# A change to a kernel

A Trainium2 kernel in raw Bass. Each change is traced through the code before it is run; then its result is given, and at the end why.

## The inputs

From the reference program:

~~~python
D_MODEL = 1024
BATCH = 1
SEQ = 1024
DEPTH = 1
CHUNK = 64
N_META = 16
Q_BLOCK = 128
NEG_INF = -1e30
RMS_EPS = 1e-6
ROPE_BASE = 10000.0
MLA_HEADS = 8
MLA_Q_LORA = 256
MLA_KV_LORA = 128
MLA_NOPE = 64
MLA_ROPE = 32
MLA_V = 64
DSA_HEADS = 8
DSA_HEAD_DIM = 64
IDX_HEADS = 8
IDX_DIM = 64
K_SEL_MAX = 256
REL_BUCKETS = 32
REL_MAX_DIST = 128
N_GROUPS = 4
EXPERTS_PER_GROUP = 8
N_EXPERTS = N_GROUPS * EXPERTS_PER_GROUP
TOP_K_EXPERTS = 2
D_EXPERT = 256
MOE_BLOCK = 128
IN_SPLITS = (
    MLA_Q_LORA,
    MLA_KV_LORA,
    MLA_ROPE,
    DSA_HEADS * DSA_HEAD_DIM,
    DSA_HEADS * DSA_HEAD_DIM,
    DSA_HEADS * DSA_HEAD_DIM,
    IDX_HEADS * IDX_DIM,
    IDX_DIM,
    IDX_HEADS,
    D_MODEL,
    D_MODEL,
)
IN_COLS = (MLA_Q_LORA + MLA_KV_LORA + MLA_ROPE + 3 * DSA_HEADS * DSA_HEAD_DIM
           + IDX_HEADS * IDX_DIM + IDX_DIM + IDX_HEADS + 2 * D_MODEL)
kernel_name = "hybrid_mla_dsa_hmoe_chunk_causal"
_drawn_inputs = setup_inputs
def setup_inputs(seed: int = 0) -> dict:
    key = jax.random.key(seed)
    ks = jax.random.split(key, 24)
    f32 = jnp.float32
    nrm = lambda k, shape, fan: jax.random.normal(k, shape, f32) * (fan ** -0.5)
    gain = lambda k, shape: 1.0 + 0.05 * jax.random.normal(k, shape, f32)
    H_A_OUT = MLA_HEADS * MLA_V
    H_B_OUT = DSA_HEADS * DSA_HEAD_DIM
    return {
        "x": jax.random.normal(ks[0], (BATCH, SEQ, D_MODEL), f32),
        "meta_tokens": jax.random.normal(ks[1], (N_META, D_MODEL), f32),
        "norm_mix_g": gain(ks[2], (DEPTH, D_MODEL)),
        "w_in": nrm(ks[3], (DEPTH, D_MODEL, IN_COLS), D_MODEL),
        "mla_cq_norm_g": gain(ks[4], (DEPTH, MLA_Q_LORA)),
        "mla_ckv_norm_g": gain(ks[5], (DEPTH, MLA_KV_LORA)),
        "w_mla_uq": nrm(ks[6], (DEPTH, MLA_Q_LORA, MLA_HEADS * (MLA_NOPE + MLA_ROPE)), MLA_Q_LORA),
        "w_mla_ukv": nrm(ks[7], (DEPTH, MLA_KV_LORA, MLA_HEADS * (MLA_NOPE + MLA_V)), MLA_KV_LORA),
        "w_branch_a": nrm(ks[8], (DEPTH, H_A_OUT, D_MODEL), H_A_OUT),
        "w_branch_b": nrm(ks[9], (DEPTH, H_B_OUT, D_MODEL), H_B_OUT),
        "w_out": nrm(ks[10], (DEPTH, D_MODEL, D_MODEL), D_MODEL),
        "rel_bias": 0.5 * jax.random.normal(ks[11], (REL_BUCKETS, DSA_HEADS), f32),
        "norm_ffn_g": gain(ks[12], (DEPTH, D_MODEL)),
        "w_router_group": nrm(ks[13], (DEPTH, D_MODEL, N_GROUPS), D_MODEL),
        "b_router_group": 0.01 * jax.random.normal(ks[14], (DEPTH, N_GROUPS), f32),
        "w_router_expert": nrm(ks[15], (DEPTH, D_MODEL, N_EXPERTS), D_MODEL),
        "b_router_expert": 0.01 * jax.random.normal(ks[16], (DEPTH, N_EXPERTS), f32),
        "w_exp_gate": nrm(ks[17], (DEPTH, N_EXPERTS, D_MODEL, D_EXPERT), D_MODEL),
        "w_exp_up": nrm(ks[18], (DEPTH, N_EXPERTS, D_MODEL, D_EXPERT), D_MODEL),
        "w_exp_down": nrm(ks[19], (DEPTH, N_EXPERTS, D_EXPERT, D_MODEL), D_EXPERT),
        "norm_final_g": gain(ks[20], (D_MODEL,)),
    }
def setup_inputs(seed=0):
    import zlib
    import numpy as np
    out = dict(_drawn_inputs(seed))
    spreads = {}
    factors = {'mla_cq_norm_g': 3.721,
     'mla_ckv_norm_g': 3.914,
     'b_router_group': 13.826,
     'b_router_expert': 13.754,
     'rel_bias': 3.605}
    for name, (base, spread) in spreads.items():
        noise = np.random.default_rng([zlib.crc32(name.encode()), seed]).standard_normal(out[name].shape)
        drawn = base * np.exp(spread * noise) if base else spread * noise
        out[name] = __import__('jax').numpy.asarray(drawn.astype(out[name].dtype))
    for name, factor in factors.items():
        out[name] = (out[name] * factor).astype(out[name].dtype)
    return out
~~~

## The kernel

This version passes the check below. Parts that the changes do not touch are left out, as marked.

~~~python
from contextlib import ExitStack
import numpy as np
import concourse.bass as bass
from concourse import mybir
ALU = mybir.AluOpType
ACT = mybir.ActivationFunctionType
AX = mybir.AxisListType
F32 = mybir.dt.float32
F32R = mybir.dt.float32r
BF16 = mybir.dt.bfloat16
I32 = mybir.dt.int32
P = 128
D = 1024
T = 1024
META = 16
L = META + T
KT = D // P
NB = T // P
EPS = 1e-6
NEG = -1e30
QL, KVL, ROPE, NOPE, VD = 256, 128, 32, 64, 64
H = 8
HD = 64
QKD = NOPE + ROPE
KSEL = 256
NG, EPG, NE, FE = 4, 8, 32, 256
BUCKETS, MAXD = 32, 128
C_LR, C_QB, C_KB, C_VB, C_QI, C_KI, C_WI, C_GA, C_GB = 0, 416, 928, 1440, 1952, 2464, 2528, 2536, 3560
LR = QL + KVL + ROPE
WID = [META + P * (i + 1) for i in range(NB)]
OFF = [sum(WID[:i]) for i in range(NB + 1)]
THIRD = [(0, 347), (347, 694), (694, L)]
REL = L + P
OVF = 15
NBLK = NE + OVF + 1
# ... lines 36 to 50 left out
    for at, table in ((K_COS, np.cos(ang)), (K_SIN, np.sin(ang))):
# ... lines 52 to 64 left out
def hybrid_layer(nc, a, out):
    ctx = ExitStack()
    with ctx:
        base = (nc.sbuf_base if isinstance(nc.sbuf_base, int) else nc.sbuf_base()) + 31 & ~31
        def at(name, shape, dt, off):
            return nc.alloc_sbuf_tensor_at(name, shape, dt, offset=base + off)
        in_use = []
        def sem(name):
            in_use.append(nc.alloc_semaphore(name=name))
            return in_use[-1]
# ... lines 75 to 90 left out
        ps = ctx.enter_context(nc.psum_tensor("ps", [P, 8, 512], F32))
        flat = ps[:, :, :].rearrange("p b n -> p (b n)")
        gates_d = dram("gates_d", (2 * KT, P, T), F32)
        rel_d = dram("rel_d", (H, P, REL), F32)
        qb_d = dram("qb_d", (4, P, T), F32)
        kb_d = dram("kb_d", (4, P, L), F32)
        vb_d = dram("vb_d", (L, H * HD), F32)
# ... lines 98 to 100 left out
        def keep(name, cols, dt=F32):
            size = (cols * (2 if dt == BF16 else 4) + 31) & ~31
            t = at(name, [P, cols], dt, small[0])
            small[0] += size
            assert small[0] <= R_H
            return t
        R_H, R_Q, R_K, R_V = 12288, 12288 + 33280, 12288 + 33280 + 32768, 12288 + 2 * 33280 + 32768
        R_M = R_V + 18432
        R_S = R_M + 9472
        R_W = R_S + 18944
        R_X = R_W + 33280
        R_END = R_X + 20480
        con = keep("con", K_W)
        identb = keep("identb", P, BF16)
        dmaskb = keep("dmaskb", 64, BF16)
# ... lines 116 to 121 left out
        ss = keep("ss", 18)
        var = keep("var", 18)
        rstd = keep("rstd", 18)
        wi = keep("wi", H * NB)
        cnt = keep("cnt", NB)
        cand = keep("cand", NB, I32)
        rej = keep("rej", NB, I32)
        bitf = keep("bitf", 1)
# ... lines 130 to 137 stand in the diff
        ident = con[:, K_ID:K_ID + P]
        hT = at("hT", [P, KT, L], F32, R_H)
        QTa = at("QTa", [P, H, T], F32, R_Q)
        KTa = at("KTa", [P, H, L], F32, R_K)
        Va = at("Va", [P, 9, H * VD], F32, R_V)
        mask = at("mask", [P, OFF[NB]], BF16, R_M)
        score = at("score", [P, OFF[NB]], F32, R_S)
        wslot = [at(f"wslot{k}", [P, KT, 512], F32, R_W + 16384 * k) for k in range(2)]
        block = nc.Block
# ... lines 147 to 152 left out
        s_con, s_gain, s_x, s_sq, s_nh, s_var, s_rstd, s_xn, s_tr, s_hT, s_cb = map(
            sem, ["s_con", "s_gain", "s_x", "s_sq", "s_nh", "s_var", "s_rstd", "s_xn", "s_tr", "s_hT", "s_cb"])
        s_wqi, s_wki, s_rel, s_relp, s_relc, s_reld = map(
            sem, ["s_wqi", "s_wki", "s_rel", "s_relp", "s_relc", "s_reld"])
        s_xs = [s_x] + [sem(f"s_x{k}") for k in range(1, 4)]
# ... lines 158 to 160 left out
        with block() as blk:
            @blk.sync
            def _(sp):
                for b in range(9):
                    if b >= 4:
                        sp.wait_ge(s_xn, b - 3)
                    src = a["x"][0, P * b:P * (b + 1), :] if b < NB else a["meta_tokens"]
# ... lines 168 to 271 left out
            def _(sp):
                sp.wait_ge(s_ij, 8)
                sp.dma_start(g_raw[0][:, :, :], w_in[:, :, piece_col[0]:piece_col[0] + 256]).then_inc(s_gws[0], 16)
                sp.wait_ge(s_ij, 11)
                sp.dma_start(g_raw[1][:, :, :], w_in[:, :, piece_col[1]:piece_col[1] + 256]).then_inc(s_gws[1], 16)
                sp.wait_ge(s_reld, 16)
# ... lines 278 to 414 left out
        with block() as blk:
# ... lines 416 to 496 left out
            def _(pool):
                for k in range(4, KT):
                    rest_rows(pool, k, s_hp)
                pool.wait_ge(s_wl, 1)
                for p in range(1, NP):
                    rest(pool, p)
            @blk.vector
            def _(dve):
# ... lines 505 to 547 left out
                for i in range(NB):
                    dve.memset(mask[0:64, OFF[i + 1] - 64:OFF[i + 1]], NEG).then_inc(s_fl, 1)
# ... lines 550 to 554 left out
        rtmp = at("rtmp", [P, 4, H, 16], F32, R_W + 26624)
        qtok = [at(f"qtok{k}", [P, H, QKD], F32, R_X + 12352 + 3072 * k) for k in range(2)]
        s_lr, s_lsq, s_lv, s_lrs, s_ln, s_lc, s_lt, s_le, s_ka = map(
            sem, ["s_lr", "s_lsq", "s_lv", "s_lrs", "s_ln", "s_lc", "s_lt", "s_le", "s_ka"])
        s_qp, s_qn, s_qt, s_qea, s_qed, s_kv, s_kva, s_kvd = map(
            sem, ["s_qp", "s_qn", "s_qt", "s_qea", "s_qed", "s_kv", "s_kva", "s_kvd"])
        kv_jobs = [("k", h, n) for h in range(H) for n in range(3)] + [("v", t, 0) for t in range(9)]
# ... lines 562 to 567 stand in the diff
                def transposes(b):
                    r = rows[b]
                    pe.wait_ge(s_ln, b + 1)
                    if b >= 2:
                        pe.wait_ge(s_le, b - 1)
                        pe.wait_ge(s_ka, b - 1)
# ... lines 574 to 576 left out
                    pe.transpose(ps[0:96, 2 + b % 2, 384:384 + r], krx[b % 2][0:r, :],
                                 ident[0:r, 0:r]).then_inc(s_lt, 1)
# ... lines 579 to 643 left out
            def kv_copy(eng, n, done):
                kind, i, part = kv_jobs[n]
                eng.wait_ge(s_kv, n + 1)
                bank = ps[:, 4 + n % 4, :]
                copy = eng.copy if n % 2 == 0 else eng.tensor_copy
                if kind == "k":
                    lo, hi = THIRD[part]
                    copy(KTa[0:NOPE, i, lo:hi], bank[0:NOPE, 0:hi - lo]).then_inc(done, 1)
                else:
                    r = min(P, L - P * i)
                    copy(Va[0:r, i, :], bank[0:r, :]).then_inc(done, 1)
            @blk.scalar
            def _(act):
                for b in range(9):
                    r = rows[b]
                    act.wait_ge(s_lr, b + 1)
                    bank = ps[0:r, b % 2, :]
                    if b:
                        act.wait_ge(s_lsq, 2 * b)
                    if b < NB:
                        act.activation(lrj[0:r, 0:QL], bank[:, 0:QL], ACT.Square,
                                       accum_out=ss[0:r, 2 * b:2 * b + 1]).then_inc(s_lsq, 1)
                    else:
                        act.copy(ss[0:r, 2 * b:2 * b + 1], con[0:r, 0:1]).then_inc(s_lsq, 1)
                    act.activation(lrj[0:r, QL:QL + KVL], bank[:, QL:QL + KVL], ACT.Square,
                                   accum_out=ss[0:r, 2 * b + 1:2 * b + 2]).then_inc(s_lsq, 1)
                    if b >= 1:
                        rope_rows(act, b - 1)
                rope_rows(act, 8)
                for b in range(NB):
                    act.wait_ge(s_qt, b + 1)
                    src = ps[0:QKD, 2 * (b % 2), :].rearrange("p (h n) -> p h n", h=4)
# ... lines 676 to 681 stand in the diff
                    r = rows[b]
                    pool.wait_ge(s_lsq, 2 * (b + 1))
                    for k, n in enumerate((QL, KVL)):
                        pool.tensor_scalar(var[0:r, 2 * b + k:2 * b + k + 1], ss[0:r, 2 * b + k:2 * b + k + 1],
                                           1.0 / n, EPS, ALU.mult, ALU.add).then_inc(s_lv, 1)
# ... lines 687 to 690 left out
            def _(dve):
                chain = [0]
                def link(ins):
                    chain[0] += 1
                    ins.then_inc(s_lc, 1)
# ... lines 696 to 700 left out
                def latents_out(b):
                    r = rows[b]
                    dve.wait_ge(s_lt, b + 1)
                    bank = ps[:, 2 + b % 2, :]
# ... lines 705 to 718 left out
                for b in range(9):
# ... lines 720 to 730 left out
                    kr = bank[:, QL + KVL:LR]
# ... lines 732 to 750 left out
                           qtok[b % 2][:, :, 80:96], c, s, t)
                    linked()
                    dve.sem_inc(s_qn, 1)
                    if b >= 1:
                        q_out(dve, b - 1)
# ... lines 756 to 971 stand in the diff
                pool.wait_ge(s_wb, 32)
        recycle()
        wo = [at(f"wo{k}", [P, KT, 512], F32, (R_V, R_W + 16384)[k]) for k in range(2)]
        wo_rest = [at(f"wo_rest{k}", [P, KT, 512], F32R, (R_V, R_W + 16384)[k]) for k in range(2)]
        wo_lead = [at(f"wo_lead{k}", [P, KT, (512, 256, 256)[k]], F32R, (R_K, R_M, R_S)[k]) for k in range(3)]
        wo_part = [(0, 0, 512), (1, 0, 256), (1, 256, 512)]
        s_ow, s_ol = sem("s_ow"), sem("s_ol")
        def wo_leading(act, n):
            half, lo, hi = wo_part[n]
            act.copy(wo_lead[n][:, :, :], wo[half][:, :, lo:hi]).then_inc(s_ow, 1)
        def wo_remainder(dve, n):
            half, lo, hi = wo_part[n]
            dve.wait_ge(s_ow, n + 1)
            dve.tensor_tensor(wo_rest[half][:, :, lo:hi], wo[half][:, :, lo:hi],
                              wo_lead[n][:, :, :].bitcast(F32), ALU.subtract).then_inc(s_ol, 1)
# ... lines 987 to 989 left out
        s_wo, s_gt, s_bp, s_y1, s_y2, s_y3 = map(
            sem, ["s_wo", "s_gt", "s_bp", "s_y1", "s_y2", "s_y3"])
        s_gts = [s_gt, sem("s_gt1")]
# ... lines 993 to 1019 left out
            def _(act):
                act.wait_ge(s_wo, 32)
                for n in range(2):
                    wo_leading(act, n)
# ... lines 1024 to 1039 left out
            def _(pool):
                for n in range(16):
                    m, part = n // 2, n % 2
                    pool.wait_ge(s_y1, n + 1)
                    pool.wait_ge(s_y2, n + 1)
                    pool.tensor_tensor(yT[:, m, 512 * part:512 * (part + 1)], ytmp[n % 2][:, 0, :],
                                       ytmp[n % 2][:, 1, :], ALU.add).then_inc(s_y3, 1)
# ... lines 1047 to 1126 left out
                def turn(b):
                    act.wait_ge(s_t2, 2 * b + 1)
                    if b >= 2:
                        act.wait_ge(s_rp, b - 1)
                    act.copy(x2T[b % 2][:, 0:4, :], ps[:, 4, :].rearrange("p (k n) -> p k n", k=4)).then_inc(s_t2a, 1)
# ... lines 1132 to 1160 left out
                def turn(b):
                    dve.wait_ge(s_t2, 2 * b + 2)
                    if b >= 2:
                        dve.wait_ge(s_rp, b - 1)
                    dve.tensor_copy(x2T[b % 2][:, 4:8, :],
                                    ps[:, 5, :].rearrange("p (k n) -> p k n", k=4)).then_inc(s_t2d, 1)
# ... lines 1167 to 1248 left out
    top = t("r_top", 2, NB)
    wgt = t("r_wgt", 2, NB)
    OH = t("r_OH", 2, NB, NE)
    both = t("r_both", NB, NE, dt=BF16)
# ... lines 1253 to 1261 left out
    e_of, p_of, b_of, q_of, s_of, blk_of = (t(f"r_{n}_of", N2) for n in "epbqsk")
# ... lines 1263 to 1266 left out
    tokf, hi, emp, tok2 = (t(f"r_tok{k}", NBLK) for k in range(4))
# ... lines 1268 to 1271 left out
    keep = R_H
# ... lines 1273 to 1281 left out
        def _(sp):
            for u in range(U):
                load_expert(sp, wts, u, u)
        @blk.scalar
        def _(act):
            act.wait_ge(s_rx, 1)
            act.activation(e4[:, :, :], e4[:, :, :], ACT.Exp).then_inc(s_rx, 1)
            act.wait_ge(s_rx, 3)
            act.activation(ev[:, :, :], ev[:, :, :], ACT.Exp).then_inc(s_rx, 1)
# ... lines 1291 to 1462 left out
    ident = con[:, K_ID:K_ID + P]
# ... lines 1464 to 1470 left out
        def _(sp):
            with sp.Fori(1, NE // U) as r:
                for u in range(U):
                    sp.wait_ge(S["m_y"], r * U + (u + 1 - U))
                    load_expert(sp, wts, r * U + u, u)
# ... lines 1476 to 1553 left out
            def turn(n, r, u, first, up=True, ahead=True):
                if up:
                    gate_up(pe, n + 1, r + (u + 1) // U, (u + 1) % U, first)
                hidden_T(pe, n, u, first)
                if ahead:
                    xpose(pe, n + 2, r + (u + 2) // U, (u + 2) % U, False)
                down(pe, n, u, first)
# ... lines 1561 to 1672 left out
        def _(sp):
            with any_used(sp), sp.Fori(0, OVF) as b:
                with used(sp, b):
                    e = sp.value_load(ov_e[0:1, bass.ds(b, 1)], min_val=0, max_val=NE - 1)
                    sp.wait_ge(S["o_done"], b + 1)
                    load_expert(sp, wts, e, 0)
# ... lines 1679 to 1726 left out
        def _(act):
            with any_used(act), act.Fori(0, OVF) as b:
                with used(act, b):
                    act.wait_ge(S["o_gu"], b + 1)
                    act.activation(sg[:, :], ps[:, 2, 0:FE], ACT.Sigmoid).then_inc(S["o_sg"], 1)
# ... lines 1732 to 1782 left out
        def _(pool):
            for b in range(NB):
                pool.wait_ge(s_sq, b + 1)
                pool.tensor_scalar(var[:, b:b + 1], ss[:, b:b + 1], 1.0 / D, EPS, ALU.mult, ALU.add).then_inc(s_v, 1)
                pool.wait_ge(s_v, b + 1)
                pool.tensor_tensor(rstd[:, b:b + 1], var[:, b:b + 1], nhalf[:, b:b + 1], ALU.pow).then_inc(s_r, 1)
# ... lines 1789 to 1821 left out
~~~

## The check

Each version is built for the chip and then run in the instruction-level simulator with its race detector on. The run must end, and the outputs must be finite and agree with the reference within bounds. A version can fail by a data race, a semaphore race, a deadlock, NaN or inf, wrong values, a read of memory that it has not written, or a refusal by the build. The simulator fills memory that was never written with NaN and refuses most reads of bytes that still belong to an earlier tile.

## Change 1, to the kernel above

~~~diff
--- before.py
+++ after.py
@@ -130,8 +130,10 @@
         biti = keep("biti", 1, I32)
         need = keep("need", NB)
         negm = keep("negm", 4)
-        den = keep("den", 4)
-        rec = keep("rec", 4)
+        den = keep("den", 16)
+        rec = keep("rec", 16)
+        top = keep("top", 2)
+        otok = [keep(f"otok{k}", 4 * P) for k in range(2)]
         rbias = keep("rbias", 36)
         rl = keep("rl", NB * 36)
         iota = con[:, K_IOTA:K_IOTA + P]
@@ -562,6 +564,11 @@
         cosv = con[:, K_COS:K_COS + 144].rearrange("p (b f) -> p b f", b=9)
         sinv = con[:, K_SIN:K_SIN + 144].rearrange("p (b f) -> p b f", b=9)
         scale_a = float((NOPE + ROPE) ** -0.5)
+        q_lead = [at(f"q_lead{k}", [P, T], F32R, R_H + 4096 * k) for k in range(2)]
+        q_rest = [at(f"q_rest{k}", [P, T], F32R, R_H + 8192 + 4096 * k) for k in range(2)]
+        KH = [at(f"KH{k}", [P, L], F32R, R_H + 16640 + 4160 * k) for k in range(2)]
+        KL = [at(f"KL{k}", [P, L], F32R, R_H + 16640 + 8320 + 4160 * k) for k in range(2)]
+        s_h0 = sem("s_h0")
         with block() as blk:
             @blk.tensor
             def _(pe):
@@ -676,6 +683,14 @@
                     act.mul(QTa[0:QKD, 0:4, P * b:P * (b + 1)], src, scale_a).then_inc(s_qea, 1)
                 for n in range(0, len(kv_jobs), 2):
                     kv_copy(act, n, s_kva)
+                    if n == 4:
+                        act.wait_ge(s_qea, NB)
+                        act.copy(q_lead[0][0:QKD, :], QTa[0:QKD, 0, :]).then_inc(s_h0, 1)
+                    if n == 8:
+                        act.wait_ge(s_ka, 9)
+                        act.wait_ge(s_kva, 2)
+                        act.wait_ge(s_kvd, 1)
+                        act.copy(KH[0][0:QKD, :], KTa[0:QKD, 0, :]).then_inc(s_h0, 1)
             @blk.gpsimd
             def _(pool):
                 for b in range(9):
@@ -756,216 +771,361 @@
                 q_out(dve, NB - 1)
                 for n in range(1, len(kv_jobs), 2):
                     kv_copy(dve, n, s_kvd)
-        pexp = [at(f"pexp{k}", [P, 1152], F32, R_X + 4608 * k) for k in range(2)]
-        pT = [at(f"pT{k}", [P, 9, P], F32, R_X + 9216 + 4608 * k) for k in range(2)]
-        otok = [at(f"otok{k}", [P, P], F32, R_X + 18432 + 512 * k) for k in range(4)]
-        sbias = [at(f"sbias{k}", [P, L], F32, R_W + 16384 + 4160 * k) for k in range(2)]
-        NST = 2 * NB * (H // 2)
-        st = [(j, i, u) for j in range(H // 2) for q in range(NB // 2) for u in range(2) for i in (q, NB - 1 - q)]
-        sbank = [0, 2]
-        def finished(n):
-            return n // 4 * 2 + n % 4 - 2 if 0 <= n < NST and n % 4 >= 2 else None
-        turns, of_step = [], []
-        for n in range(NST + 2):
-            of_step.append(len(turns))
-            if finished(n - 2) is not None:
-                turns.append(("o", n - 2, 0))
-            if n < NST:
-                turns += [("p", n, g) for g in range((st[n][1] + 5) // 4)]
-        of_step.append(len(turns))
-        last_p = {n: k for k, (kind, n, _) in enumerate(turns) if kind == "p"}
-        def attention(tag, q_of, k_of, v, o_out, sparse, tbias, loads):
-            (s_qk, s_mx, s_ml, s_ex, s_t, s_ea, s_ed, s_pv, s_rc, s_on, s_z) = map(
-                sem, [tag + x for x in ("qk", "mx", "ml", "ex", "t", "ea", "ed", "pv", "rc", "on", "z")])
-            def copied(eng, k):
-                eng.wait_ge(s_ea, k // 2 + 1)
-                if k:
-                    eng.wait_ge(s_ed, (k + 1) // 2)
-            with block() as blk:
-                @blk.sync
-                def _(sp):
-                    for dst, src, done, pairs in loads:
-                        if pairs:
-                            sp.wait_ge(s_qk, 2 * NB * pairs)
-                        sp.dma_start(dst, src).then_inc(done, 16)
-                @blk.tensor
-                def _(pe):
-                    def qk(n):
-                        j, i, u = st[n]
-                        if n >= 2:
-                            pe.wait_ge(s_mx if sparse else s_ex, n - 1)
-                        o, w = sbank[n % 2] * 512, WID[i]
-                        for c in range(0, w, 512):
-                            m = min(512, w - c)
-                            dst = flat[:, o + c:o + c + m]
-                            if sparse:
-                                pe.matmul(dst, identb[:, :], mask[:, OFF[i] + c:OFF[i] + c + m],
-                                          start=True, stop=False)
-                                mm = pe.matmul(dst, q_of(j, i, u), k_of(j, u, c, m), start=False, stop=True)
-                            else:
-                                lo = max(c, w - 64)
-                                tail = lo < c + m
-                                mm = pe.matmul(dst, q_of(j, i, u), k_of(j, u, c, m), start=True,
-                                               stop=not tail)
-                                if tail:
-                                    mm = pe.matmul(flat[:, o + lo:o + c + m], identb[:, :],
-                                                   dmaskb[:, lo - (w - 64):c + m - (w - 64)],
-                                                   start=False, stop=True)
-                        mm.then_inc(s_qk, 1)
-                    def turn(k):
-                        kind, n, g = turns[k]
-                        if kind == "p":
-                            pe.wait_ge(s_ex, n + 1)
-                        else:
-                            pe.wait_ge(s_on, n + 1)
-                        if k >= 2:
-                            pe.wait_ge(s_ea if k % 2 == 0 else s_ed, k // 2)
-                        bank = ps[:, 5 + k % 2, :]
-                        if kind == "p":
-                            for t in range(4 * g, min(4 * g + 4, st[n][1] + 2)):
-                                mm = pe.transpose(bank[:, P * (t % 4):P * (t % 4 + 1)],
-                                                  pexp[n % 2][:, P * t:P * (t + 1)], ident)
-                        else:
-                            mm = pe.transpose(bank[:, 0:P], otok[finished(n) % 4][:, :], ident)
-                        mm.then_inc(s_t, 1)
-                    def pv(n):
-                        j, i, u = st[n]
-                        if sparse and n == 0:
-                            pe.wait_ge(s_vb, 32)
-                        copied(pe, last_p[n])
-                        if n >= 1:
-                            pe.wait_ge(s_on, n)
-                        h = 2 * j + u
-                        for t in range(i + 2):
-                            r = P if t <= i else META
-                            mm = pe.matmul(ps[:, 7, 0:VD], pT[n % 2][0:r, t, :],
-                                           v[0:r, t, VD * h:VD * (h + 1)], start=(t == 0), stop=(t == i + 1))
-                        mm.then_inc(s_pv, 1)
-                    pe.wait_ge(s_z, 2)
-                    if sparse:
-                        pe.wait_ge(s_qb, 16)
-                        pe.wait_ge(s_kb, 16)
-                    qk(0)
-                    for n in range(NST + 2):
-                        if n + 1 < NST:
-                            qk(n + 1)
-                        mine = range(of_step[n], of_step[n + 1])
-                        for k in mine[:2]:
-                            turn(k)
-                        if 1 <= n <= NST:
-                            pv(n - 1)
-                        for k in mine[2:]:
-                            turn(k)
-                def copies(eng, n, parity, late=False):
-                    mine = range(of_step[n], of_step[n + 1])
-                    for k in mine[2:] if late else mine[:2]:
-                        if k % 2 != parity:
-                            continue
-                        kind, m, g = turns[k]
-                        eng.wait_ge(s_t, k + 1)
-                        copy = eng.copy if parity == 0 else eng.tensor_copy
-                        bank = ps[:, 5 + k % 2, :]
-                        if kind == "p":
-                            if m >= 2:
-                                eng.wait_ge(s_pv, m - 1)
-                            c = min(4, st[m][1] + 2 - 4 * g)
-                            ins = copy(pT[m % 2][:, 4 * g:4 * g + c, :],
-                                       bank[:, 0:P * c].rearrange("p (t q) -> p t q", t=c))
-                        else:
-                            j, i, _u = st[m]
-                            ins = copy(o_out[:, j, P * i:P * (i + 1)], bank[:, 0:P])
-                        ins.then_inc(s_ea if parity == 0 else s_ed, 1)
-                @blk.scalar
-                def _(act):
-                    def exp(n):
-                        i = st[n][1]
-                        act.wait_ge(s_ml, n + 1)
-                        if n >= 2:
-                            act.wait_ge(s_t, last_p[n - 2] + 1)
-                        if n >= 4:
-                            act.wait_ge(s_rc, n - 3)
-                        o, w = sbank[n % 2] * 512, WID[i]
-                        src = sbias[n % 2][:, 0:w] if sparse else flat[:, o:o + w]
-                        act.activation(pexp[n % 2][:, 0:w], src, ACT.Exp, bias=negm[:, n % 4:n % 4 + 1],
-                                       scale=1.0, accum_out=den[:, n % 4:n % 4 + 1]).then_inc(s_ex, 1)
-                    act.wait_ge(s_z, 2)
-                    exp(0)
-                    for n in range(NST + 2):
-                        copies(act, n, 0)
-                        if n + 1 < NST:
-                            exp(n + 1)
-                        copies(act, n, 0, late=True)
-                @blk.vector
-                def _(dve):
-                    def row_max(n):
-                        j, i, u = st[n]
-                        dve.wait_ge(s_qk, n + 1)
-                        o, w = sbank[n % 2] * 512, WID[i]
-                        if n >= 4:
-                            dve.wait_ge(s_ex, n - 3)
-                        if sparse:
-                            h = 2 * j + u
-                            if n >= 2:
-                                dve.wait_ge(s_ex, n - 1)
-                                dve.wait_ge(s_ml, n - 1)
-                            dve.wait_ge(s_tb[h], 16)
-                            c = P * (NB - 1 - i)
-                            dve.tensor_tensor_reduce(sbias[n % 2][:, 0:w], flat[:, o:o + w],
-                                                     tbias[:, h, c:c + w], 1.0, -3.0e38, ALU.add,
-                                                     ALU.max, rec[:, n % 2:n % 2 + 1]).then_inc(s_mx, 1)
-                            dve.wait_ge(s_mx, n + 1)
-                            dve.tensor_scalar(negm[:, n % 4:n % 4 + 1], rec[:, n % 2:n % 2 + 1], -1.0, None,
-                                              ALU.mult).then_inc(s_ml, 1)
-                        else:
-                            dve.tensor_reduce(negm[:, n % 4:n % 4 + 1], flat[:, o:o + w], AX.X, ALU.max,
-                                              negate=True).then_inc(s_ml, 1)
-                    def norm(n):
-                        dve.wait_ge(s_ex, n + 1)
-                        if n >= 2:
-                            dve.wait_ge(s_on, n - 1)
-                        dve.reciprocal(rec[:, 2 + n % 2:3 + n % 2], den[:, n % 4:n % 4 + 1]).then_inc(s_rc, 1)
-                        dve.wait_ge(s_rc, n + 1)
-                        dve.wait_ge(s_pv, n + 1)
-                        slot = n // 4 * 2 % 4 + n % 2
-                        before = n - n % 4 - 8 + n % 2 + 2
-                        if before >= 0:
-                            dve.wait_ge(s_t, turns.index(("o", before, 0)) + 1)
-                        u = st[n][2]
-                        dve.tensor_scalar(otok[slot][:, VD * u:VD * (u + 1)], ps[:, 7, 0:VD],
-                                          rec[:, 2 + n % 2:3 + n % 2], None, ALU.mult).then_inc(s_on, 1)
-                    for k in range(2):
-                        dve.memset(pexp[k][:, :], 0.0).then_inc(s_z, 1)
-                    row_max(0)
-                    for n in range(NST + 2):
-                        if n + 1 < NST:
-                            row_max(n + 1)
-                        copies(dve, n, 1)
-                        copies(dve, n, 1, late=True)
-                        if 1 <= n <= NST:
-                            norm(n - 1)
+                    if n == 7:
+                        dve.wait_ge(s_h0, 1)
+                        dve.tensor_tensor(q_rest[0][0:QKD, :], QTa[0:QKD, 0, :], q_lead[0][0:QKD, :].bitcast(F32),
+                                          ALU.subtract).then_inc(s_h0, 1)
+                    if n == 13:
+                        dve.wait_ge(s_h0, 3)
+                        dve.tensor_tensor(KL[0][0:QKD, :], KTa[0:QKD, 0, :], KH[0][0:QKD, :].bitcast(F32),
+                                          ALU.subtract).then_inc(s_h0, 1)
+        VS = [at(f"VS{k}", [P, 9, 2 * VD], F32R, R_W + 16384 + 7168 + 4608 * k) for k in range(2)]
+        px_lo = [at(f"px{i}", [P, P * (i + 2)], F32, R_W + 16384 + 512 * ((0, 2, 5, 9)[i])) for i in range(4)]
+        px_hi = [[at(f"px{nm}{i}", [P, P * (i + 2)], F32, home + 512 * (0, 6, 13, 21)[i - 4]) for i in range(4, NB)]
+                 for nm, home in (("a", R_S), ("b", R_H))]
+        RING = 4
+        pH = [at(f"pH{k}", [P, 512], F32R, R_X + 4096 * k) for k in range(RING)]
+        pL = [at(f"pL{k}", [P, 512], F32R, R_X + 4096 * k + 2048) for k in range(RING)]
+        oT = [at(f"oT{k}", [P, 512], F32, R_X + 4096 * RING + 2048 * k) for k in range(2)]
+        otmp = [at(f"otmp{k}", [P, 4, VD], F32, R_S + 16384 + 1024 * k) for k in range(2)]
         OaT = at("OaT", [P, 4, T], F32, R_W)
         ObT = at("ObT", [P, 4, T], F32, R_S)
-        QbT = at("QbT", [P, 4, T], F32, R_Q)
-        KbT = at("KbT", [P, 4, L], F32, R_K)
-        Vb = at("Vb", [P, 9, H * HD], F32, R_V)
-        tbias = at("tbias", [P, H, L], F32, R_H)
-        s_qb, s_kb, s_vb = sem("s_qb"), sem("s_kb"), sem("s_vb")
-        s_tb = [sem(f"s_tb{h}") for h in range(H)]
+        KR = [at(f"KR{k}", [P, L], F32, R_K + 4160 * k) for k in range(2)]
+        QR = [at(f"QR{k}", [P, T], F32, R_K + 8320 + 4096 * k) for k in range(2)]
+        QS = [at(f"QS{k}", [P, T], F32R, R_Q + 4096 * k) for k in range(2)]
+        sbias = [at(f"sbias{k}", [P, L], F32, R_V + 4160 * k) for k in range(2)]
+        tb = [at(f"tb{k}", [P, L], F32, (R_Q + 8192, R_V + 8320)[k]) for k in range(2)]
+        VR = [at(f"VR{k}", [P, 9, HD], F32, (R_Q + 12352, R_V + 12480)[k]) for k in range(2)]
+        wbr = [at(f"wbr{k}", [P, 4, D], F32, (R_Q + 16384, R_K + 16640)[k]) for k in range(2)]
+        s_qr, s_kr, s_vd, s_tb = ([sem(f"s_{nm}{k}") for k in range(2)] for nm in ("qr", "kr", "vd", "tb"))
+        s_wb = sem("s_wb")
         skewed = [bass.AP(tensor=rel_d.tensor, offset=h * P * REL + P - 1, ap=[[REL - 1, P], [1, L]])
                   for h in range(H)]
-        attention("a_", lambda j, i, u: QTa[0:QKD, 2 * j + u, P * i:P * (i + 1)],
-                  lambda j, u, c, m: KTa[0:QKD, 2 * j + u, c:c + m], Va, OaT, False, None,
-                  [(tbias[:, h, :], skewed[h], s_tb[h], 0) for h in range(H)]
-                  + [(QbT[:, :, :], qb_d.rearrange("j p t -> p j t"), s_qb, 2),
-                     (KbT[:, :, :], kb_d.rearrange("j p t -> p j t"), s_kb, 2)])
-        wbr = [at(f"wbr{k}", [P, 4, D], F32, (R_Q + 16384, R_K + 16640)[k]) for k in range(2)]
-        s_wb = sem("s_wb")
-        attention("b_", lambda j, i, u: QbT[64 * u:64 * u + 64, j, P * i:P * (i + 1)],
-                  lambda j, u, c, m: KbT[64 * u:64 * u + 64, j, c:c + m], Vb, ObT, True, tbias,
-                  [(Vb[:, 0:8, :], vb_d[0:T, :].rearrange("(t p) c -> p t c", p=P), s_vb, 0),
-                   (Vb[0:META, 8, :], vb_d[T:L, :], s_vb, 0)]
-                  + [(wbr[k][:, :, :], a[name][0].rearrange("(k p) c -> p k c", p=P), s_wb, 0)
-                   for k, name in enumerate(("w_branch_a", "w_branch_b"))])
+        HH = 2 * H
+        NSS = 2 * HH
+        ORDER = ((0, 1, 2, 3), (4, 5, 7, 6))
+        NTILE = (5, 9)
+        SB = (0, 3 * 512)
+        def sparse(s):
+            return s >= 2 * H
+        def block_of(g):
+            return ORDER[g // 4 % 2][g % 4]
+        def chunks(w):
+            edge = 0 if w <= 512 else w // 2 if w <= 1024 else (w - 512) // 2
+            cuts = [0] + list(range(edge, w, 512)) * (edge > 0) + [w]
+            return (512 - edge) % 512, list(zip(cuts, cuts[1:]))
+        def scores(g):
+            return SB[g % 2] + chunks(WID[block_of(g)])[0]
+        def low(s, t):
+            return P * max(0, t - 1 - 4 * (s % 2))
+        def px(s, i):
+            return px_lo[i] if i < 4 else px_hi[int(sparse(s))][i - 4]
+        turns, qk_after = [], {}
+        for s in range(NSS + 2):
+            mine = [("p", s, t) for t in range(NTILE[s % 2])] if s < NSS else []
+            if s >= 2 and (s - 2) // 2 % 2 == 1:
+                mine.insert(2, ("o", s - 2, 0))
+            if 1 <= s <= NSS:
+                mine.insert(4, ("q", s - 1, 0))
+            if s < NSS:
+                ahead = {0: 4 * s + 5, 1: 4 * s + 6, 3: 4 * s + 7} if s % 2 == 0 else \
+                        {0: 4 * s + 4, 1: 4 * s + 5, 3: 4 * s + 6, 5: 4 * s + 7, 8: 4 * s + 8}
+                for b, g in ahead.items():
+                    if g < 4 * NSS:
+                        qk_after[len(turns) + b] = g
+            turns += mine
+        turn_of = {turn: k for k, turn in enumerate(turns)}
+        p_no = {turn: k for k, turn in enumerate(t for t in turns if t[0] == "p")}
+        final_p = max(k for k, turn in enumerate(turns) if turn[0] == "p")
+        pv_after = {k: [n for n in range(k + 1) if turns[n][0] == "p" and min(n + 2, final_p) == k]
+                    for k in range(len(turns))}
+        o_no = {turn: k for k, turn in enumerate(t for t in turns if t[0] == "o")}
+        FIRST = 5
+        def last_tile(s):
+            return ("p", s, NTILE[s % 2] - 1)
+        def bank_of(k):
+            return ps[:, 5 + k % 2, :]
+        (s_qk, s_mx, s_ml, s_ex, s_t, s_ld, s_rs, s_pv, s_ot, s_qa, s_rc, s_om, s_oe, s_z, s_vz, s_hl, s_hr, s_vl,
+         s_vr) = map(sem, ["s_qk", "s_mx", "s_ml", "s_ex", "s_t", "s_ld", "s_rs", "s_pv", "s_ot", "s_qa", "s_rc",
+                           "s_om", "s_oe", "s_z", "s_vz", "s_hl", "s_hr", "s_vl", "s_vr"])
+        with block() as blk:
+            @blk.sync
+            def _(sp):
+                for h in range(H):
+                    j, u, k, hh = h // 2, h % 2, h % 2, H + h
+                    sp.wait_ge(s_hr, 6 if h < 2 else 2 * (hh - 2) - 1)
+                    for dup in range(2):
+                        sp.dma_start(QR[k][64 * dup:64 * (dup + 1), :], qb_d[j, 64 * u:64 * (u + 1), :]
+                                     ).then_inc(s_qr[k], 16)
+                    if h >= 2:
+                        sp.wait_ge(s_hr, 2 * (hh - 2))
+                    for dup in range(2):
+                        sp.dma_start(KR[k][64 * dup:64 * (dup + 1), :], kb_d[j, 64 * u:64 * (u + 1), :]
+                                     ).then_inc(s_kr[k], 16)
+                    if h == 1:
+                        sp.wait_ge(s_vr, 2 * H)
+                    if h >= 2:
+                        sp.wait_ge(s_mx, 8 * (h - 1))
+                    sp.dma_start(tb[k][:, :], skewed[h]).then_inc(s_tb[k], 16)
+                    if h >= 2:
+                        sp.wait_ge(s_vr, 2 * (hh - 1))
+                    c = slice(HD * h, HD * (h + 1))
+                    sp.dma_start(VR[k][:, 0:8, :], vb_d[0:T, c].rearrange("(t p) c -> p t c", p=P)
+                                 ).then_inc(s_vd[k], 16)
+                    sp.dma_start(VR[k][0:META, 8, :], vb_d[T:L, c]).then_inc(s_vd[k], 16)
+                    if h == 1:
+                        sp.wait_ge(s_hr, 2 * (H - 1))
+                        for k, name in enumerate(("w_branch_a", "w_branch_b")):
+                            sp.dma_start(wbr[k][:, :, :], a[name][0].rearrange("(k p) c -> p k c", p=P)
+                                         ).then_inc(s_wb, 16)
+            @blk.tensor
+            def _(pe):
+                def qk(g):
+                    s, i = g // 4, block_of(g)
+                    hh = s // 2
+                    if g % 8 == 0:
+                        if hh == 0:
+                            pe.wait_ge(s_h0, 4)
+                        else:
+                            pe.wait_ge(s_hr, 2 * hh)
+                    if g >= 2:
+                        if sparse((g - 2) // 4):
+                            pe.wait_ge(s_mx, g - 8 * H - 1)
+                        else:
+                            pe.wait_ge(s_ex, g - 1)
+                    o, w, own = scores(g), WID[i], slice(P * i, P * (i + 1))
+                    _, parts = chunks(w)
+                    kh, kl = KH[hh % 2], KL[hh % 2]
+                    if sparse(s):
+                        q = QS[hh % 2][:, own]
+                        for lo, hi in parts:
+                            pe.matmul(flat[:, o + lo:o + hi], identb[:, :], mask[:, OFF[i] + lo:OFF[i] + hi],
+                                      start=True, stop=False)
+                        for lo, hi in parts:
+                            pe.matmul(flat[:, o + lo:o + hi], q, kh[:, lo:hi], start=False, stop=False)
+                        for lo, hi in parts:
+                            mm = pe.matmul(flat[:, o + lo:o + hi], q, kl[:, lo:hi], start=False, stop=True)
+                    else:
+                        qh, ql = q_lead[hh % 2][0:QKD, own], q_rest[hh % 2][0:QKD, own]
+                        for lo, hi in parts:
+                            pe.matmul(flat[:, o + lo:o + hi], qh, kh[0:QKD, lo:hi], start=True, stop=False)
+                        for lo, hi in parts:
+                            pe.matmul(flat[:, o + lo:o + hi], qh, kl[0:QKD, lo:hi], start=False, stop=False)
+                        for lo, hi in parts:
+                            pe.matmul(flat[:, o + lo:o + hi], ql, kh[0:QKD, lo:hi], start=False, stop=hi < w)
+                        mm = pe.matmul(flat[:, o + w - 64:o + w], identb[:, :], dmaskb[:, :], start=False, stop=True)
+                    mm.then_inc(s_qk, 1)
+                def turn(k):
+                    kind, s, t = turns[k]
+                    if kind == "p" and t == 0:
+                        pe.wait_ge(s_ex, 4 * s + 4)
+                        pe.wait_ge(s_z, 8 if s < 2 * H + 1 else 12)
+                    if kind == "q":
+                        pe.wait_ge(s_ot, s + 1)
+                    if kind == "o":
+                        pe.wait_ge(s_om, s + 1)
+                    if k >= 2:
+                        before = turns[k - 2]
+                        if before[0] == "p":
+                            pe.wait_ge(s_rs, p_no[before] + 1)
+                        elif before[0] == "q":
+                            pe.wait_ge(s_qa, before[1] + 1)
+                        else:
+                            pe.wait_ge(s_oe, o_no[before] + 1)
+                    bank = bank_of(k)
+                    for b in range(low(s, t) // P if kind == "p" else 0, 4):
+                        dst = bank[:, P * b:P * (b + 1)]
+                        if kind == "p":
+                            mm = pe.transpose(dst, px(s, 4 * (s % 2) + b)[:, P * t:P * (t + 1)], ident)
+                        elif kind == "q":
+                            mm = pe.transpose(dst, oT[s % 2][:, P * b:P * (b + 1)], ident)
+                        else:
+                            mm = pe.transpose(dst, otok[s % 2][:, P * b:P * (b + 1)], ident)
+                    mm.then_inc(s_t, 1)
+                def pv(k):
+                    kind, s, t = turns[k]
+                    hh, n, lo = s // 2, p_no[turns[k]], low(s, t)
+                    if t == 0:
+                        pe.wait_ge(s_vr, 2 * (hh + 1))
+                        if s >= 1:
+                            pe.wait_ge(s_ot, s)
+                    pe.wait_ge(s_rs, n + 1)
+                    v, dst = VS[hh % 2][:, t, :], ps[:, 7, lo:512]
+                    pe.matmul(dst, v, pH[n % RING][:, lo:512], start=(t == 0), stop=False)
+                    pe.matmul(dst, v, pL[n % RING][:, lo:512], start=False,
+                              stop=(t == NTILE[s % 2] - 1)).then_inc(s_pv, 1)
+                for g in range(FIRST):
+                    qk(g)
+                for k in range(len(turns)):
+                    turn(k)
+                    for n in pv_after[k]:
+                        pv(n)
+                    if k in qk_after:
+                        qk(qk_after[k])
+            @blk.scalar
+            def _(act):
+                def exp(g):
+                    s, i = g // 4, block_of(g)
+                    act.wait_ge(s_ml, g + 1)
+                    if s >= 2:
+                        act.wait_ge(s_t, turn_of[("p", s - 2, i + 1)] + 1)
+                    if s >= 4:
+                        act.wait_ge(s_rc, s - 3)
+                    o, w, c = scores(g), WID[i], 4 * (s % 4) + i % 4
+                    src = sbias[g % 2][:, 0:w] if sparse(s) else flat[:, o:o + w]
+                    act.activation(px(s, i)[:, 0:w], src, ACT.Exp, bias=negm[:, g % 4:g % 4 + 1], scale=1.0,
+                                   accum_out=den[:, c:c + 1]).then_inc(s_ex, 1)
+                for g in range(FIRST):
+                    exp(g)
+                for k in range(len(turns)):
+                    kind, s, t = turns[k]
+                    if kind == "p":
+                        n, lo = p_no[turns[k]], low(s, t)
+                        act.wait_ge(s_t, k + 1)
+                        if n >= RING:
+                            act.wait_ge(s_pv, n - RING + 1)
+                        act.copy(pH[n % RING][:, lo:512], bank_of(k)[:, lo:512]).then_inc(s_ld, 1)
+                    elif kind == "o":
+                        act.wait_ge(s_t, k + 1)
+                        to, j = (ObT, s // 4 - 4) if sparse(s) else (OaT, s // 4)
+                        act.copy(to[:, j, 512 * (s % 2):512 * (s % 2 + 1)], bank_of(k)).then_inc(s_oe, 1)
+                    for before in pv_after[k]:
+                        done = turns[before][1]
+                        if turns[before] != last_tile(done):
+                            continue
+                        act.wait_ge(s_pv, p_no[turns[before]] + 1)
+                        if done >= 2:
+                            act.wait_ge(s_t, turn_of[("q", done - 2, 0)] + 1)
+                        act.copy(oT[done % 2][:, :], ps[:, 7, :]).then_inc(s_ot, 1)
+                    if k - 1 in qk_after:
+                        exp(qk_after[k - 1])
+            @blk.vector
+            def _(dve):
+                def pads(s, blocks):
+                    for i in blocks:
+                        dve.memset(px(s, i)[:, WID[i]:P * (i + 2)], 0.0).then_inc(s_z, 1)
+                def row_max(g):
+                    s, i = g // 4, block_of(g)
+                    if g == 4 * (2 * H + 1):
+                        dve.wait_ge(s_qk, 8 * H)
+                        pads(s, range(4, NB))
+                    dve.wait_ge(s_qk, g + 1)
+                    o, w = scores(g), WID[i]
+                    if g >= 4:
+                        dve.wait_ge(s_ex, g - 3)
+                    if sparse(s):
+                        h = s // 2 - H
+                        dve.wait_ge(s_ex, g - 1)
+                        dve.wait_ge(s_ml, g - 1)
+                        if g % 8 == 0:
+                            dve.wait_ge(s_tb[h % 2], 16 * (h // 2 + 1))
+                            dve.wait_ge(s_vr, 2 * H)
+                        c = P * (NB - 1 - i)
+                        dve.tensor_tensor_reduce(sbias[g % 2][:, 0:w], flat[:, o:o + w], tb[h % 2][:, c:c + w],
+                                                 1.0, -3.0e38, ALU.add, ALU.max,
+                                                 top[:, g % 2:g % 2 + 1]).then_inc(s_mx, 1)
+                        dve.wait_ge(s_mx, g - 8 * H + 1)
+                        dve.tensor_scalar(negm[:, g % 4:g % 4 + 1], top[:, g % 2:g % 2 + 1], -1.0, None,
+                                          ALU.mult).then_inc(s_ml, 1)
+                    else:
+                        dve.tensor_reduce(negm[:, g % 4:g % 4 + 1], flat[:, o:o + w], AX.X, ALU.max,
+                                          negate=True).then_inc(s_ml, 1)
+                pads(0, range(NB))
+                for g in range(FIRST):
+                    row_max(g)
+                for k in range(len(turns)):
+                    kind, s, t = turns[k]
+                    if kind == "p":
+                        if t == 0:
+                            dve.wait_ge(s_ex, 4 * s + 4)
+                            c = 4 * (s % 4)
+                            if s >= 4:
+                                dve.wait_ge(s_om, s - 3)
+                            dve.reciprocal(rec[:, c:c + 4], den[:, c:c + 4]).then_inc(s_rc, 1)
+                        n, lo = p_no[turns[k]], low(s, t)
+                        dve.wait_ge(s_ld, n + 1)
+                        dve.tensor_tensor(pL[n % RING][:, lo:512], bank_of(k)[:, lo:512],
+                                          pH[n % RING][:, lo:512].bitcast(F32), ALU.subtract).then_inc(s_rs, 1)
+                    elif kind == "q":
+                        dve.wait_ge(s_t, k + 1)
+                        if s >= 2:
+                            dve.wait_ge(s_om, s - 1)
+                        both = bank_of(k).rearrange("p (b l c) -> p b c l", b=4, l=2)
+                        dve.tensor_reduce(otmp[s % 2][:, :, :], both, AX.X, ALU.add).then_inc(s_qa, 1)
+                    if k in qk_after:
+                        row_max(qk_after[k])
+            @blk.gpsimd
+            def _(pool):
+                def scaled(s):
+                    u, c = s // 2 % 2, 4 * (s % 4)
+                    pool.wait_ge(s_qa, s + 1)
+                    pool.wait_ge(s_rc, s + 1)
+                    if s >= 4:
+                        before = ("o", 4 * (s // 4) - 4 + 2 + s % 2, 0)
+                        pool.wait_ge(s_t, turn_of[before] + 1)
+                    pool.tensor_tensor(otok[s % 2][:, :].rearrange("p (b c) -> p b c", b=4)[:, :, VD * u:VD * (u + 1)],
+                                       otmp[s % 2][:, :, :],
+                                       rec[:, c:c + 4].unsqueeze(2).to_broadcast([P, 4, VD]),
+                                       ALU.mult).then_inc(s_om, 1)
+                def values(hh):
+                    if hh >= 2:
+                        pool.wait_ge(s_pv, p_no[last_tile(2 * (hh - 2) + 1)] + 1)
+                    if hh < H:
+                        raw = Va[:, :, VD * hh:VD * (hh + 1)]
+                    else:
+                        pool.wait_ge(s_vd[hh % 2], 32 * ((hh - H) // 2 + 1))
+                        raw = VR[hh % 2][:, :, :]
+                    to = VS[hh % 2]
+                    pool.tensor_copy(to[:, 0:8, 0:VD], raw[:, 0:8, :]).then_inc(s_vl, 1)
+                    pool.tensor_copy(to[0:META, 8, 0:VD], raw[0:META, 8, :]).then_inc(s_vl, 1)
+                    pool.wait_ge(s_vl, 2 * (hh + 1))
+                    pool.tensor_tensor(to[:, 0:8, VD:2 * VD], raw[:, 0:8, :], to[:, 0:8, 0:VD].bitcast(F32),
+                                       ALU.subtract).then_inc(s_vr, 1)
+                    pool.tensor_tensor(to[0:META, 8, VD:2 * VD], raw[0:META, 8, :], to[0:META, 8, 0:VD].bitcast(F32),
+                                       ALU.subtract).then_inc(s_vr, 1)
+                def queries(hh):
+                    k = hh % 2
+                    if hh < H:
+                        pool.tensor_copy(q_lead[k][0:QKD, :], QTa[0:QKD, hh, :]).then_inc(s_hl, 1)
+                        pool.wait_ge(s_hl, 2 * hh - 1)
+                        pool.tensor_tensor(q_rest[k][0:QKD, :], QTa[0:QKD, hh, :], q_lead[k][0:QKD, :].bitcast(F32),
+                                           ALU.subtract).then_inc(s_hr, 1)
+                    else:
+                        pool.wait_ge(s_qr[k], 32 * ((hh - H) // 2 + 1))
+                        pool.tensor_copy(QS[k][:, :], QR[k][:, :]).then_inc(s_hl, 1)
+                        pool.wait_ge(s_hl, 2 * hh - 1)
+                        pool.tensor_tensor(QS[k][64:128, :], QR[k][64:128, :], QS[k][64:128, :].bitcast(F32),
+                                           ALU.subtract).then_inc(s_hr, 1)
+                        pool.wait_ge(s_hr, 2 * hh - 1)
+                def keys(hh):
+                    k = hh % 2
+                    if hh < H:
+                        rows_k, raw = QKD, KTa[0:QKD, hh, :]
+                    else:
+                        pool.wait_ge(s_kr[k], 32 * ((hh - H) // 2 + 1))
+                        rows_k, raw = P, KR[k][:, :]
+                    pool.tensor_copy(KH[k][0:rows_k, :], raw).then_inc(s_hl, 1)
+                    pool.wait_ge(s_hl, 2 * hh)
+                    pool.tensor_tensor(KL[k][0:rows_k, :], raw, KH[k][0:rows_k, :].bitcast(F32),
+                                       ALU.subtract).then_inc(s_hr, 1)
+                for k in range(2):
+                    pool.memset(VS[k][:, 8, :].bitcast(F32), 0.0).then_inc(s_vz, 1)
+                pool.wait_ge(s_vz, 2)
+                values(0)
+                queries(1)
+                for s in range(NSS):
+                    hh = (s + 1) // 2
+                    if s % 2 == 1:
+                        if hh < HH:
+                            values(hh)
+                        if hh + 1 < HH:
+                            pool.wait_ge(s_qk, 8 * hh)
+                            queries(hh + 1)
+                    elif hh + 1 < HH:
+                        keys(hh + 1)
+                    if s >= 1:
+                        scaled(s - 1)
+                scaled(NSS - 1)
         with block() as blk:
             @blk.gpsimd
             def _(pool):
~~~

### Trace

**1. Hunks in order.**
- Small region: `den`/`rec` grow to 16 columns; `top` and two 512-column `otok` tiles are added.
- New F32R tiles `q_lead`, `q_rest`, `KH`, `KL` in R_H, plus semaphore `s_h0`.
- The act and dve kv loops build head 0's splits at n = 4, 8, 7 and 13.
- Both `attention` calls are replaced by one block over 32 steps: score banks 0-4, transpose banks 5-6, PV bank 7. New semaphores and tiles sit in R_H, R_Q, R_K, R_V, R_S, R_W and R_X.

**2. Small region.** Growth is 32 + 32 + 32 + 4096 = 4192 B under `assert small[0] <= R_H` (12288). Several `keep` calls are left out, so no total can be formed.

**3. Byte ranges.**
- R_H: q tiles 0-16384; KH/KL 16640-33280, which ends at R_Q.
- R_W: OaT 0-16384; px_lo covers (2+3+4+5)·512 = 7168, up to 23552; VS to 32768 of 33280.
- R_S: px_hi "a" takes 30·512 = 15360; otmp 16384-18432 of 18944.
- R_X: 4·4096 + 2·2048 = 20480, exactly the region.
- R_K: KR 0-8320, QR to 16512, wbr1 from 16640.
- R_V: sbias to 8320, tb1 to 12480, VR1 to 14784.

Simultaneous tiles do not overlap; reuse over time is taken below.

**4. `s_h0`.** act copies q_lead (1) at n=4 after `act.wait_ge(s_qea, NB)`. dve at n=7 waits 1, and the only first increment is act's. act at n=8 waits `s_kva` 2 and `s_kvd` 1, which are jobs 2 and 1 of head 0, and `s_ka` 9. dve's wait for 3 needs all three earlier increments, so their order is immaterial. PE's wait for 4 needs every one. Could q_lead overwrite an hT that is still read? act has passed `s_lr` 9 by then, so the latent products have completed; the remaining PE lines of that block are not printed.

**5. Score banks.** Do scores reach bank 5, where the transposes go? Widths are 144, 272, 400, 528, 656, 784, 912, 1040. Up to 1024, `chunks` spans at most two banks. 1040 gives cuts 0, 264, 776, 1040 at offset 248, three banks. Block 7 stands third in `(4, 5, 7, 6)`, so g is even and it uses banks 0-2. Odd g stay in banks 3-4. Each part lies in its own bank, so `start=True` clears no neighbour. The 64-column tail always lies in the last part.

**6. The g schedule.** FIRST covers 0-4; s=0 adds 5, 6, 7; s=1 adds 8-12; s=2 adds 13-15; s=3 adds 16-20. Every g occurs once. Dense qk(g) waits `s_ex` g-1, which is exp(g-2). The tight case is qk(14) at s=2, b=1: it needs exp(12), issued by act one turn after b=8 of s=1. That step has ten turns, so exp(12) comes first. Sparse qk(g) waits `s_mx` g-65, exactly ttr(g-2); g=64 and 65 take the dense wait.

**7. Turn ring.** PE turn k waits for the consumer of turn k-2: `s_rs`, `s_qa` or `s_oe`. act copies pH, waiting `s_pv` n-3 for slot n%4. dve subtracts after `s_ld` n+1, which also orders pL reuse and keeps dve off the bank while act reads it. PV of turn n runs after turn n+2, so act's wait for PV n-4 is always met earlier in PE's program. At `final_p` three PVs run together; their subtractions depend only on turns already issued. No cycle results.

**8. PV padding.** All 128 rows of tile t enter PV. Tile i+1 has 16 live columns; `pads` zeroes the other 112, and PE waits `s_z` 8, then 12 from s=17. VS tile 8 has 16 written rows; `pool.memset(VS[k][:, 8, :].bitcast(F32), 0.0)` covers the rest and is ordered by `s_vz`. `low` drops block b exactly when its last tile i+1 is below t.

**9. px reuse.** exp(g) waits for turn ("p", s-2, i+1), the last reader of that block. px_hi "b" overlaps q_lead/q_rest: the first writes are the pads at g=68, behind `dve.wait_ge(s_qk, 8 * H)`, and exp(68) waits on `s_ml` after them. ObT overlaps px "a" and is first written by turn o(18), long after s=15's transposes; act has waited on that later turn's `s_t`.

**10. PV result path.** oT waits the last PV and q(s-2). The next PV waits `s_ot`. q yields [query, lead|rest]; `"p (b l c) -> p b c l"` sums l, which is the split of V. otmp waits `s_om` s-1. den and rec use column 4·(s%4)+i%4; exp waits `s_rc` s-3 and the reciprocal waits `s_om` s-3. otok reuse at s=4 waits o(2) and at s=5 waits o(3), the right readers.

**11. Head splits on pool.** Head 1 gives `s_hr` 1, 2; PE head hh waits 2·hh. Pool waits `s_qk` 8·hh before rewriting slot (hh+1)%2, and keys follow in program order. values(hh) waits the last PV of head hh-2. The Trainium skill warns that consecutive Pool instructions are no barrier between cores; each dependent subtraction has a wait on `s_hl` or `s_vl`. The in-place QS subtraction uses equal elements. Duplicated K rows make lead and rest both meet KH and KL.

**12. DMA reuse.** `s_hr` 6 means queries(3) and keys(3) are done, so QTa and KTa heads 0-3 are free for KR, QR, tb0 and VR0. wbr waits 14: queries(7) is 13 and keys(7) is 14. tb1 waits `s_vr` 16, and sbias has the same wait at g=64, so Va is consumed. Reloads wait 2·(hh-2)-1, 2·(hh-2), `s_mx` 8·(h-1) and `s_vr` 2·(hh-1), each matching the previous reader. Each counted pair of DMAs totals 32 before the next load of that slot.

**13. Pool/sync cycle?** queries(8) at pool step 13 needs only sp's h=0 loads; values(9) at step 17 needs `s_vr` 16 from step 13. queries(12) at step 21 follows sp's `s_mx` 16, whose last score g=79 is issued at s=18. dve at s=18 needs scaled(14), made in pool step 15. It advances.

**14. Operand legality.** Pool touches SBUF only. The dve subtraction has one PSUM input. fp32r widths are even. The F32 memset into an F32R tile and the `to_broadcast` operand rest on builder behaviour not printed.

**15. Weighing.** No ordering or value fault was found. The riskiest access is the reuse of q_lead's bytes by px "b", closed by `dve.wait_ge(s_qk, 8 * H)`. What remains is the unseen small-region total and builder checks on F32R. A pass is forecast.

Verdict before the run: it passes the check (chance of passing: 77 in 100).

### Result

The version passed the check. It also gave the right result on a Trainium2 chip.

## Why change 1 passed

A near version read memory that it had not written, or went out of bounds:

~~~text
RuntimeError: Attempt to read data for sbuf tensor KH0_4497 (id: 91) accessed memory that's potentially conflicting with
  - KH0s_3677 (line 70, 
~~~

From that version to this one:

~~~diff
--- before.py
+++ after.py
@@ -566,7 +566,7 @@
         scale_a = float((NOPE + ROPE) ** -0.5)
         q_lead = [at(f"q_lead{k}", [P, T], F32R, R_H + 4096 * k) for k in range(2)]
-        q_rest0 = at("q_rest0s", [P, T], F32R, R_H + 8192)
-        KH0 = at("KH0s", [P, L], F32R, R_H + 16640)
-        KL0 = at("KL0s", [P, L], F32R, R_H + 16640 + 8320)
+        q_rest = [at(f"q_rest{k}", [P, T], F32R, R_H + 8192 + 4096 * k) for k in range(2)]
+        KH = [at(f"KH{k}", [P, L], F32R, R_H + 16640 + 4160 * k) for k in range(2)]
+        KL = [at(f"KL{k}", [P, L], F32R, R_H + 16640 + 8320 + 4160 * k) for k in range(2)]
         s_h0 = sem("s_h0")
         with block() as blk:
@@ -691,5 +691,5 @@
                         act.wait_ge(s_kva, 2)
                         act.wait_ge(s_kvd, 1)
-                        act.copy(KH0[0:QKD, :], KTa[0:QKD, 0, :]).then_inc(s_h0, 1)
+                        act.copy(KH[0][0:QKD, :], KTa[0:QKD, 0, :]).then_inc(s_h0, 1)
             @blk.gpsimd
             def _(pool):
@@ -774,12 +774,10 @@
                     if n == 7:
                         dve.wait_ge(s_h0, 1)
-                        dve.tensor_tensor(q_rest0[0:QKD, :], QTa[0:QKD, 0, :], q_lead[0][0:QKD, :].bitcast(F32),
+                        dve.tensor_tensor(q_rest[0][0:QKD, :], QTa[0:QKD, 0, :], q_lead[0][0:QKD, :].bitcast(F32),
                                           ALU.subtract).then_inc(s_h0, 1)
                     if n == 13:
                         dve.wait_ge(s_h0, 3)
-                        dve.tensor_tensor(KL0[0:QKD, :], KTa[0:QKD, 0, :], KH0[0:QKD, :].bitcast(F32),
+                        dve.tensor_tensor(KL[0][0:QKD, :], KTa[0:QKD, 0, :], KH[0][0:QKD, :].bitcast(F32),
                                           ALU.subtract).then_inc(s_h0, 1)
-        KH = [at(f"KH{k}", [P, L], F32R, R_H + 16640 + 4160 * k) for k in range(2)]
-        KL = [at(f"KL{k}", [P, L], F32R, R_H + 16640 + 8320 + 4160 * k) for k in range(2)]
         VS = [at(f"VS{k}", [P, 9, 2 * VD], F32R, R_W + 16384 + 7168 + 4608 * k) for k in range(2)]
         px_lo = [at(f"px{i}", [P, P * (i + 2)], F32, R_W + 16384 + 512 * ((0, 2, 5, 9)[i])) for i in range(4)]
@@ -793,5 +791,4 @@
         OaT = at("OaT", [P, 4, T], F32, R_W)
         ObT = at("ObT", [P, 4, T], F32, R_S)
-        q_rest = [at(f"q_rest{k}", [P, T], F32R, R_H + 8192 + 4096 * k) for k in range(2)]
         KR = [at(f"KR{k}", [P, L], F32, R_K + 4160 * k) for k in range(2)]
         QR = [at(f"QR{k}", [P, T], F32, R_K + 8320 + 4096 * k) for k in range(2)]
~~~

The place where the near version broke is the handover of head 0's splits from the kv loops to the attention block. The change allocates `KH`, `KL` and `q_rest` once, before both blocks. act writes `act.copy(KH[0][0:QKD, :], KTa[0:QKD, 0, :])` and dve writes `q_rest[0]` and `KL[0]`; PE's `qk(0)` reads the same handles, through `kh, kl = KH[hh % 2], KL[hh % 2]` and, for `q_rest[0]`, through `ql`, after `pe.wait_ge(s_h0, 4)`.

The near version wrote head 0 through `KH0s`, `KL0s` and `q_rest0s`, then allocated `KH`, `KL` and `q_rest` at the same addresses under new names. Its message reports a read of `KH0_4497` conflicting with `KH0s_3677`: the bytes still belonged to the earlier tensor. The reader is likely PE's first matmul with `kh`, because the preceding operand `q_lead[0]` had one handle in both versions. `KL0s` and `q_rest0s` would likely have been refused next; not run.

The deciding rule comes from the stated check and the message: the simulator refuses most reads of bytes written under one tensor when they are read under an overlapping one that has not itself written them. Addresses and waits were equal, so the near version would likely compute the same values on the chip; not run.

The trace in hindsight. Steps 4 to 13 decided it: the recounted values agree, among them `s_h0` 4, cuts 0, 264, 776, 1040, `s_mx` g-65, `s_hr` 6 and 14, and g=79 issued at s=18. The gap is in steps 3 and 4: they check head 0's byte ranges and ordering, but never that `KH[0]`, `KL[0]` and `q_rest[0]` are read under the handle that was written, which is where the near version fell. Step 15 named px "b" as the riskiest access instead. The result settles step 2's total, which rested on left-out `keep` lines, step 4's unseen hT readers, and step 14's F32R memset and broadcast operand.

To carry over. When a change fills a buffer in one block and reads it in a later one, check that writer and reader use the same allocated tensor, not merely the same offset under another name, because this simulator tracks which tensor the bytes belong to.
